# A change to a kernel

A Trainium2 kernel in Tile. Each change is traced through the code before it is run; then its result is given, and at the end why.

## The inputs

From the reference program:

~~~python
D_MODEL = 1024
BATCH = 1
SEQ = 512
DEPTH = 2
DEC_BATCH = 1
DEC_SEQ = 32
PAST_LEN = 512
CHUNK = 64
EPS = 1e-6
D_FF = 2816
PLE_DIM = 256
N_BRANCH = 4
BRANCH_WIDTH = D_MODEL // 2
POOL_WINDOWS = (2, 4, 8, 16)
POOL_GROUPS = len(POOL_WINDOWS)
POOL_GROUP_DIM = BRANCH_WIDTH // POOL_GROUPS
POOL_HIST = max(POOL_WINDOWS) - 1
SB_HEAD_DIM = 64
SB_HEADS = BRANCH_WIDTH // SB_HEAD_DIM
SB_WIDTH = SB_HEADS * SB_HEAD_DIM
SB_BLOCK = 128
GMLP_CHUNK = 128
GMLP_GROUPS = 4
GMLP_GROUP_DIM = BRANCH_WIDTH // GMLP_GROUPS
GLA_HEADS = 4
GLA_DK = BRANCH_WIDTH // (2 * GLA_HEADS)
GLA_DV = BRANCH_WIDTH // GLA_HEADS
GLA_GATE_RANK = 16
GLA_GATE_NORMALIZER = 16.0
IN_SPLITS = (BRANCH_WIDTH,
             SB_WIDTH, SB_WIDTH, SB_WIDTH,
             BRANCH_WIDTH, BRANCH_WIDTH,
             GLA_HEADS * GLA_DK, GLA_HEADS * GLA_DK,
             GLA_HEADS * GLA_DV, GLA_GATE_RANK,
             GLA_HEADS * GLA_DV,
             N_BRANCH * D_MODEL)
~~~

The reference program's inputs, by name, type and shape:

~~~text
x_prompt: float32 [1, 512, 1024]
x_sample: float32 [1, 32, 1024]
p_prompt: float32 [2, 1, 512, 256]
p_sample: float32 [2, 1, 32, 256]
cache_sb_k: float32 [2, 1, 512, 8, 64]
cache_sb_v: float32 [2, 1, 512, 8, 64]
state_pool: float32 [2, 1, 15, 512]
state_gla: float32 [2, 1, 4, 64, 128]
norm_ffn1: float32 [2, 1024]
ffn1_w1: float32 [2, 1024, 2816]
ffn1_w3: float32 [2, 1024, 2816]
ffn1_w2: float32 [2, 2816, 1024]
norm_mix: float32 [2, 1024]
w_in: float32 [2, 1024, 8720]
pool_w: float32 [2, 4, 128, 128]
pool_scale: float32 [2, 512]
sb_q_norm: float32 [2, 64]
sb_k_norm: float32 [2, 64]
gmlp_ws: float32 [2, 4, 128, 128]
gmlp_b: float32 [2, 4, 128]
gla_wa2: float32 [2, 16, 256]
gla_ba: float32 [2, 256]
gla_out_norm: float32 [2, 128]
w_branch: float32 [2, 4, 512, 1024]
w_out: float32 [2, 1024, 1024]
norm_ffn2: float32 [2, 1024]
ffn2_w1: float32 [2, 1024, 2816]
ffn2_w3: float32 [2, 1024, 2816]
ffn2_w2: float32 [2, 2816, 1024]
norm_ple: float32 [2, 1024]
ple_w_gate: float32 [2, 1024, 1024]
ple_w_proj: float32 [2, 256, 1024]
~~~

## The kernel

This version passes the check below. Parts that the changes do not touch are left out, as marked.

~~~python
from contextlib import ExitStack
import numpy as np
import concourse.bass as bass
import concourse.tile as tile
from concourse import mybir
from concourse._compat import with_exitstack
F32 = mybir.dt.float32
F32R = mybir.dt.float32r
BF16 = mybir.dt.bfloat16
U8 = mybir.dt.uint8
AF = mybir.ActivationFunctionType
ALU = mybir.AluOpType
D = 1024
S = 512
NS = 32
T = S + NS
HT = T // 2
DEPTH = 2
DFF = 2816
BW = 512
PLE = 256
EPS = 1e-6
GC = 0.7978845608028654
FF_PARTS = ((0, 8), (8, 8), (16, 6))
QUAD = ("a22", "a11", "s1", "s3", "a12", "s2", "s4")
FF_PARTS7 = ((0, 4), (4, 6), (10, 6), (16, 6))
OFF = dict(xp=0, q=512, k=1024, v=1536, gu=2048, gv=2560, lq=3072, lk=3328, lv=3584,
           la=4096, lr=4112, g0=4624)
BRANCHES = (0, 2, 3, 1)
LEVELS = (32, 16, 8, 4, 2, 1)
TW = 320
RAW_BUFS, W_BUFS, S_BUFS, T_BUFS = 3, 12, 57, 14
def shape_constants():
    i = np.arange(128)
    ident = np.eye(128)
    m1024 = np.full((128, 128), 1.0 / 1024)
    bd64 = (i[:, None] // 64 == i[None, :] // 64) / 64.0
    m128 = np.full((128, 128), 1.0 / 128)
# ... lines 39 to 43 left out
    blk = np.zeros((8, 128, 128))
    order = [32, 16, 8, 4, "pre", 2, 1, "suf"]
    tp, t = i[:, None], i[None, :]
    for n, h in enumerate(order):
        c0 = t // 64 * 64
        if h == "pre":
            on = (tp >= c0) & (tp <= t)
        elif h == "suf":
            on = (tp > t) & (tp < c0 + 64)
        else:
            mid = t // (2 * h) * (2 * h) + h
            on = np.where(t >= mid, (tp >= mid) & (tp <= t), (tp > t) & (tp < mid))
        blk[n] = on / 16.0
    blk = blk.transpose(1, 0, 2).reshape(128, 1024)
    inv = np.broadcast_to(1.0 / (np.arange(16) + 1.0), (128, 16))
# ... lines 59 to 66 left out
class Weights:
    def __init__(self, nc, raw_p, w_p):
        self.nc, self.raw_p, self.w_p = nc, raw_p, w_p
        self.chunks, self.jobs = [], []
        self.n_dma = self.n_split = self.live = 0
        self.raw_live = 0
        self.late = None
    def chunk(self, src, k0, nk, n0, ncols):
        step = max(1, 1024 // (nk * 128)) * 128
        hs = []
        for c in range(0, ncols, step):
            w = min(step, ncols - c)
            ck = dict(src=src, k0=k0, nk=nk, n0=n0 + c, n=w, left=1, raw=None, queued=False)
            job = dict(ck=ck, c=0, w=w, uses=2 * max(1, w // 128), hi=None, lo=None, queued=False, cks=[ck],
                       slots=1 if w < 128 else 2, kind=None)
            hs += [(job, o) for o in range(0, w, 128)]
        return hs
    def quad(self, src, n0):
        c0, c1 = [dict(src=src, n0=n0, nk=8, n=128, first=b, left=1, raw=None, queued=False) for b in ("a22", "a11")]
        js = {name: dict(cks=[c1] if name in ("a11", "s3") else [c0, c1] if name == "s2" else [c0], of=(c0, c1),
                         slots=1, uses=1, hi=None, lo=None, queued=False, kind=name) for name in QUAD}
        return {name: (j, 0) for name, j in js.items()}
    def block(self, ck, name):
        n0 = ck["n0"] + 128 * (int(name[1]) - 1)
        return ck["src"].rearrange("(k p) n -> p k n", p=128)[:, int(name[2]) - 1::2, n0:n0 + 128]
    def load_blocks(self, ck, raw):
        self.nc.sync.dma_start(out=raw[:, 4:8], in_=self.block(ck, "a21"))
        self.nc.sync.dma_start(out=raw[:, 0:4], in_=self.block(ck, ck["first"]))
        self.nc.gpsimd.dma_start(out=raw[:, 4:8], in_=self.block(ck, ck["first"]), accum_op=ALU.add)
    def order(self, h):
        job = h[0]
        if not job["queued"]:
            job["queued"] = True
            self.jobs.append(job)
            for ck in job["cks"]:
                if not ck["queued"]:
                    ck["queued"] = True
                    self.chunks.append(ck)
    def load(self):
        while self.n_dma < len(self.chunks) and self.raw_live < RAW_BUFS:
            ck = self.chunks[self.n_dma]
            raw = self.raw_p.tile([128, ck["nk"], ck["n"]], F32, tag="raw", name="raw")
            ck["raw"] = raw
            self.raw_live += 1
            self.n_dma += 1
            if "first" in ck:
                self.load_blocks(ck, raw)
                continue
            src = ck["src"][ck["k0"] * 128:(ck["k0"] + ck["nk"]) * 128, ck["n0"]:ck["n0"] + ck["n"]]
            self.nc.sync.dma_start(out=raw, in_=src.rearrange("(k p) n -> p k n", p=128))
    def done_with(self, ck):
        ck["left"] -= 1
        if ck["left"] == 0:
            ck["raw"] = False
            self.raw_live -= 1
        self.load()
    def slot(self, nk, w, name="w"):
        return self.w_p.tile([128, nk, w], F32R, tag="w", name=name)
    def split_next(self, lower=None):
        job = self.jobs[self.n_split]
        self.n_split += 1
        for ck in job["cks"]:
            while ck["raw"] is None:
                self.load()
        self.live += job["slots"]
        if job["kind"]:
            self.split_operand(job)
            return
        w = job["w"]
        if w < 128:
            both = self.slot(ck["nk"], 2 * w)
            hi, lo = both[:, :, 0:w], both[:, :, w:2 * w]
        else:
            both = hi = self.slot(ck["nk"], w, "hi")
            lo = self.slot(ck["nk"], w, "lo")
        src = ck["raw"][:, :, job["c"]:job["c"] + job["w"]]
        self.nc.scalar.copy(hi, src)
        self.finish()
        def low():
            (lower or self.nc.vector).tensor_tensor(out=lo, in0=src, in1=hi.bitcast(F32), op=ALU.subtract)
            self.done_with(ck)
        self.late = (job, low)
        job["hi"], job["lo"] = both, lo
    def split_operand(self, job):
        name, (c0, c1) = job["kind"], job["of"]
        both = self.slot(8, 128)
        hi, lo = both[:, 0:4], both[:, 4:8]
        v = self.nc.vector
        c = c1 if name in ("a11", "s3") else c0
        raw = c["raw"]
        src = raw[:, 4:8] if name in ("s1", "s2", "s3") else raw[:, 0:4]
        if name == "s2":
            v.tensor_tensor(out=src, in0=src, in1=c1["raw"][:, 0:4], op=ALU.add)
            self.done_with(c1)
        if name == "s4":
            v.tensor_tensor(out=src, in0=src, in1=raw[:, 4:8], op=ALU.add)
        self.nc.scalar.copy(hi, src)
        self.finish()
        def low():
            v.tensor_tensor(out=lo, in0=src, in1=hi.bitcast(F32), op=ALU.subtract)
            if name == "a22":
                self.nc.sync.dma_start(out=src, in_=self.block(c0, "a12"))
            if name == "s4":
                self.done_with(c0)
        self.late = (job, low)
        job["hi"], job["lo"] = hi, lo
    def finish(self):
        if self.late is not None:
            (_, low), self.late = self.late, None
            low()
    def pump(self, n=1):
        self.load()
        for _ in range(n):
            if self.n_split < len(self.jobs) and self.live + self.jobs[self.n_split]["slots"] <= W_BUFS:
                self.split_next()
            else:
                self.finish()
    def get(self, h):
        job, o = h
        while job["hi"] is None:
            assert self.live + self.jobs[self.n_split]["slots"] <= W_BUFS, "weight slots"
            self.split_next()
        if self.late is not None and self.late[0] is job:
            self.finish()
        return job["hi"], job["lo"], o
    def used(self, h):
        job = h[0]
        job["uses"] -= 1
        if job["uses"] == 0:
            self.live -= job["slots"]
@with_exitstack
def tile_encoder_step(ctx: ExitStack, tc: tile.TileContext, a, outs):
    nc = tc.nc
    (y_p, y_s, o_kp, o_vp, o_poolp, o_glap, o_ks, o_vs, o_pools, o_glas, o_gv) = outs
    cst = ctx.enter_context(tc.tile_pool(name="cst", bufs=1))
    lay = ctx.enter_context(tc.tile_pool(name="lay", bufs=2))
    raw_p = ctx.enter_context(tc.tile_pool(name="raw", bufs=RAW_BUFS))
    w_p = ctx.enter_context(tc.tile_pool(name="w", bufs=W_BUFS))
    s_p = ctx.enter_context(tc.tile_pool(name="s", bufs=S_BUFS))
    t_p = ctx.enter_context(tc.tile_pool(name="t", bufs=T_BUFS))
    ps_m = ctx.enter_context(tc.tile_pool(name="ps_m", bufs=4, space=bass.MemoryType.PSUM))
    ps_s = ctx.enter_context(tc.tile_pool(name="ps_s", bufs=4, space=bass.MemoryType.PSUM))
    park = tc.dram_tile([24, 128, T], F32, name="park")
    def st(name, dt=F32, w=T):
        return s_p.tile([128, w], dt, tag="S", name=name)
    def tt_(name="t", dt=F32, w=HT):
        return t_p.tile([128, TW], dt, tag="T", name=name)[:, 0:w]
    def pm():
        return ps_m.tile([128, HT], F32, tag="m", name="pm")
    side = dict(free=4)
    chains = []
    def ps1():
        side["free"] -= 1
        assert side["free"] >= 0
        return ps_s.tile([128, 512], F32, tag="s", name="ps")
    def rel(n=1):
        side["free"] += n
    def need(n):
        while side["free"] < n:
            yield "wait"
    def start(gen, front=False):
        c = dict(gen=gen, done=False)
        chains.insert(0, c) if front else chains.append(c)
        return c
    def rel_later(n=1):
        later(lambda: rel(n))
    def step(c):
        try:
            return next(c["gen"]) != "wait"
        except StopIteration:
            c["done"] = True
            chains.remove(c)
            return True
    lead = []
    def tick(n=1):
        side["hot"] = False
        for c in lead:
            if not c["done"] and step(c):
                n -= 1
        if side["hot"]:
            return
        for c in [c for c in chains if c not in lead]:
            if n <= 0:
                break
            if not c["done"] and step(c):
                n -= 1
    def drain(c):
        while not c["done"]:
            if step(c):
                continue
            for x in list(chains):
                if x is not c and not x["done"]:
                    step(x)
    W = Weights(nc, raw_p, w_p)
    NCF = a["cf"].shape[1]
    ident = cst.tile([128, 128], F32, name="ident")
    m1024 = cst.tile([128, 128], F32, name="m1024")
    bd64 = cst.tile([128, 128], F32R, name="bd64")
    m128 = cst.tile([128, 128], F32R, name="m128")
    inv = cst.tile([128, 16], F32, name="inv")
    ntri = cst.tile([128, 128], F32R, name="ntri")
    nones = cst.tile([128, 128], F32R, name="nones")
    causal = cst.tile([128, 128], BF16, name="causal")
    causal_s = cst.tile([128, 64], BF16, name="causal_s")
    ident16 = cst.tile([128, 128], BF16, name="ident16")
    masks = cst.tile([128, 7, 128], U8, name="masks")
    one = cst.tile([128, 1], F32, name="one")
    eps = cst.tile([128, 1], F32, name="eps")
# ... lines 275 to 291 left out
    def ln_set():
        if not act["ln"]:
            nc.scalar.preload_act_table_set("natural_log_exp_and_others")
            act["ln"] = True
    def ln1p(out, x, p=128):
        ln_set()
        nc.scalar.activation(out, x, AF.Ln, bias=one[0:p], scale=1.0)
    def tanh(out, x, scale):
        act["ln"] = False
        nc.scalar.activation(out, x, AF.Tanh, scale=scale)
    def tanh_half(x, w=HT):
        t = tt_("sg")[:, 0:w]
        tanh(t, x, 0.5)
        return t
    def one_more_times(out, t, x):
        nc.vector.scalar_tensor_tensor(out=out, in0=t, scalar=1.0, in1=x, op0=ALU.add, op1=ALU.mult)
    late = []
    def settle():
        fs = list(late)
        late.clear()
        for f in fs:
            f()
    later = late.append
    def split_to(hi, lo, src, now=True):
        def low():
            nc.vector.tensor_tensor(out=lo, in0=src, in1=hi.bitcast(F32), op=ALU.subtract)
        nc.scalar.copy(hi, src)
        low() if now else later(low)
    def rsqrt_of(ps, r):
        ln_set()
        nc.scalar.activation(r, ps, AF.Ln, bias=eps, scale=1.0)
        nc.scalar.activation(r, r, AF.Exp, scale=-0.5)
    def mean(ps, weights, parts):
        for j, x in enumerate(parts):
            nc.tensor.matmul(ps, lhsT=weights, rhs=x, start=j == 0, stop=j == 1)
    def hs(h):
        return slice(h * HT, (h + 1) * HT)
    def mm(ps, wh, pairs, h, first=True, last=True):
        hi, lo, o = W.get(wh)
        n = len(pairs)
        for k, (xh, xl) in enumerate(pairs):
            for j, (w, x) in enumerate(((hi, xh), (hi, xl), (lo, xh))):
                nc.tensor.matmul(ps, lhsT=w[:, k, o:o + 128], rhs=x[:, hs(h)],
                                 start=first and k == 0 and j == 0, stop=last and k == n - 1 and j == 2)
        W.used(wh)
    hook = []
    def hooked():
        if hook:
            hook.pop()()
    def unit(fn, ticks=1, pump=1):
        W.pump(pump)
        settle()
        fn()
        tick(ticks)
    def unit7(fn, pump=1):
        settle()
        W.pump(pump)
        fn()
        tick()
    class Norm:
        def __init__(self, x, gain):
            self.x, self.gain = x, gain
            self.acc = self.r = None
            self.out = [None] * 8
        def update(self, m, h):
            s = hs(h)
            if self.out[m] is None:
                self.out[m] = (st(f"nh{m}", F32R), st(f"nl{m}", F32R))
            hi, lo = (p[:, s] for p in self.out[m])
            xs, g = self.x[m][:, s], self.gain[:, m:m + 1]
            nc.scalar.mul(hi, xs, g)
            later(lambda: nc.vector.scalar_tensor_tensor(out=lo, in0=xs, scalar=g, in1=hi.bitcast(F32),
                                                         op0=ALU.mult, op1=ALU.subtract))
            self.square(m, s)
        def square(self, m, s):
            xs = self.x[m][:, s]
            if self.acc is None:
                self.acc = st("acc")
            if m == 0:
                nc.scalar.square(self.acc[:, s], xs)
            else:
                q = tt_("sq")
                nc.scalar.square(q, xs)
                eng = nc.gpsimd if m < 7 else nc.vector
                eng.tensor_tensor(out=self.acc[:, s], in0=self.acc[:, s], in1=q, op=ALU.add)
        def stats(self):
            self.r = st("r")
            for h in (0, 1):
                assert side["free"] > 0
                ps = ps1()
                nc.tensor.matmul(ps[:, 0:HT], lhsT=m1024, rhs=self.acc[:, hs(h)], start=True, stop=True)
                rsqrt_of(ps[:, 0:HT], self.r[:, hs(h)])
                rel()
            self.acc = None
        def scale(self, ps, h):
            u = tt_("u")
            self.scale_to(u, ps, h)
            return u
        def scale_to(self, out, ps, h):
            nc.vector.tensor_tensor(out=out, in0=ps, in1=self.r[:, hs(h)], op=ALU.mult)
    class PreNorm(Norm):
        def __init__(self, x, gain):
            super().__init__(x, gain)
            self.y = [[None] * 4, [None] * 4]
            self.last = None
            self.sums = [None] * 4
        def update(self, m, h):
            s = hs(h)
            if m < 7:
                self.square(m, s)
                return
            q = tt_("sq")
            nc.scalar.square(q, self.x[m][:, s])
            self.last = lambda: nc.vector.tensor_tensor(out=self.acc[:, s], in0=self.acc[:, s], in1=q, op=ALU.add)
        def finish(self):
            f, self.last = self.last, None
            f()
        def stats(self, h):
            if self.r is None:
                self.r = st("r")
            assert side["free"] > 0
            ps = ps1()
            nc.tensor.matmul(ps[:, 0:HT], lhsT=m1024, rhs=self.acc[:, hs(h)], start=True, stop=True)
            rsqrt_of(ps[:, 0:HT], self.r[:, hs(h)])
            rel()
            if h == 1:
                self.acc = None
        def normalise(self, h, ks):
            s = hs(h)
            low = None
            for m in ks:
                if self.out[m] is None:
                    self.out[m] = (st(f"nh{m}", F32R), st(f"nl{m}", F32R))
                if self.y[h][m // 2] is None:
                    self.y[h][m // 2] = st("y")
                hi, lo = (p[:, s] for p in self.out[m])
# ... lines 428 to 432 left out
                def low(hi=hi, lo=lo, y=y, g=g):
                    nc.vector.scalar_tensor_tensor(out=lo, in0=y, scalar=g, in1=hi.bitcast(F32),
                                                   op0=ALU.mult, op1=ALU.subtract)
            low()
        def combine(self):
            self.minus = lay.tile([128, 8], F32, tag="minus", name="minus")
            nc.vector.tensor_scalar(self.minus, self.gain, -1.0, None, op0=ALU.mult)
            for j in range(4):
# ... lines 441 to 447 left out
                sa, sb = st("sa"), st("sb")
                t1 = sa[:, 0:HT]
                nc.scalar.mul(t1, d[:, 0:HT], g)
                b12 = tt_("b12")
                nc.scalar.mul(b12, y2[:, 0:HT], g)
                yield
                b22 = y2[:, HT:T]
                stt = nc.vector.scalar_tensor_tensor
                stt(out=sa[:, HT:T], in0=b22, scalar=m2, in1=t1, op0=ALU.mult, op1=ALU.subtract)
                nc.scalar.copy(ha, sa)
                stt(out=sb[:, 0:HT], in0=b22, scalar=g2, in1=b12, op0=ALU.mult, op1=ALU.subtract)
                stt(out=sb[:, HT:T], in0=d[:, HT:T], scalar=m2, in1=t1, op0=ALU.mult, op1=ALU.add)
                nc.scalar.copy(hb, sb)
                yield
                for h_, l_, s_ in ((ha, la, sa), (hb, lb, sb)):
                    nc.vector.tensor_tensor(out=l_, in0=s_, in1=h_.bitcast(F32), op=ALU.subtract)
                yield
        def block(self, name):
            if name[0] == "b":
                m0, s = {"b11": (0, 0), "b21": (1, 0), "b22": (1, 1)}[name]
                return [[p[:, hs(s)] for p in self.out[2 * j + m0]] for j in range(4)]
            i = int(name[1]) - 1
            return [[p[:, hs(i % 2)] for p in self.sums[j][i // 2]] for j in range(4)]
    def run_tail(n, fn, norm):
        order = [(m, h) for m in range(n - 2) for h in (0, 1)] + [(m, h) for h in (0, 1) for m in (n - 2, n - 1)]
        if isinstance(norm, PreNorm):
            for m, h in order[:-1]:
                if (m, h) == (6, 1):
                    def begin():
                        norm.stats(0)
                        norm.normalise(0, range(0, 2))
                    hook.append(begin)
                unit7(lambda: fn(m, h))
                if (m, h) == (7, 0):
                    later(norm.finish)
            settle()
            norm.normalise(0, range(2, 6))
            W.pump(1)
            fn(*order[-1])
            norm.finish()
            tick(1)
            norm.normalise(0, range(6, 8))
            return
        for m, h in order:
            unit7(lambda: fn(m, h))
        if norm is not None:
            mid[:] = [0, norm.stats]
    mid = [0, None]
    def middle(place=0):
        if mid[1] is not None and mid[0] == place:
            f, mid[1] = mid[1], None
            f()
    plan = []
    for L in range(DEPTH):
        pl = {}
        def ffn_plan(key, w1, w3, w2, parts):
            p1, p3, p2 = [], [], []
            for (f0, nf) in parts:
                for f in range(f0, f0 + nf, 2):
                    c3 = W.chunk(w3, 0, 8, f * 128, 256)
                    p3 += c3
                    if parts is FF_PARTS7 and f0 > 0:
                        q = W.quad(w1, f * 128)
                        p1 += [q, None]
                        for x in [q[n] for n in QUAD[:-1]] + [c3[0], q["s4"], c3[1]]:
                            W.order(x)
                        continue
                    c1 = W.chunk(w1, 0, 8, f * 128, 256)
                    p1 += c1
                    for x in (c1[0], c3[0], c1[1], c3[1]):
                        W.order(x)
                w = []
                for m in range(0, 8, 2):
                    w += W.chunk(w2, f0, nf, m * 128, 256)
                for x in w:
                    W.order(x)
                p2.append(w)
            pl[key] = (p1, p3, p2)
        def z_plan(key, off, n):
            w_in = a["w_in"][L]
            res = []
            c = off
            while c < off + n:
                w = min(256, off + n - c)
                res += W.chunk(w_in, 0, 8, c, w)
                c += w
            for x in res:
                W.order(x)
            pl[key] = res
        ffn_plan("ffn1", a["ffn1_w1"][L], a["ffn1_w3"][L], a["ffn1_w2"][L], FF_PARTS if L == 0 else FF_PARTS7)
        for key, n in (("xp", 512), ("la", 16), ("lq", 256), ("lk", 256), ("lv", 512), ("gv", 512), ("gu", 512),
                       ("lr", 512), ("q", 512), ("k", 512), ("v", 512)):
# ... lines 540 to 546 left out
        for j in range(33):
            if j < 32:
                W.order(gts[j])
            if j > 0:
                W.order(brs[j - 1])
        pl["gates"] = (gts, brs)
        wo = []
        for m in range(0, 8, 2):
            wo += W.chunk(a["w_out"][L], 0, 8, m * 128, 256)
        for x in wo:
            W.order(x)
        pl["w_out"] = wo
        ffn_plan("ffn2", a["ffn2_w1"][L], a["ffn2_w3"][L], a["ffn2_w2"][L], FF_PARTS7)
        pg = []
        for m in range(0, 8, 2):
# ... lines 562 to 567 left out
        plan.append(pl)
    def ffn(p, x, norm, nxt):
        p1, p3, p2 = p
        for part, (f0, nf) in enumerate(FF_PARTS):
# ... lines 572 to 595 left out
            if last:
                norm.out = None
                ln_set()
            def d_unit(m, h):
                ps = pm()
                mm(ps, p2[part][m], act, h)
                nc.vector.scalar_tensor_tensor(out=x[m][:, hs(h)], in0=ps, scalar=0.25, in1=x[m][:, hs(h)],
                                               op0=ALU.mult, op1=ALU.add)
                if last:
                    nxt.update(m, h)
            if last:
                run_tail(8, d_unit, nxt)
            else:
                for m in range(8):
                    for h in (0, 1):
                        unit(lambda: d_unit(m, h))
    def ffn7(p, x, norm, nxt, at_end=None):
        p1, p3, p2 = p
        act = {}
        def half_done(f, h, t, ps, sign=1.0):
            if f not in act:
                act[f] = (st("ah", F32R), st("al", F32R))
            if sign > 0:
                nc.vector.tensor_tensor(out=t, in0=t, in1=ps, op=ALU.mult)
            else:
                nc.vector.scalar_tensor_tensor(out=t, in0=t, scalar=-1.0, in1=ps, op0=ALU.mult, op1=ALU.mult)
            split_to(act[f][0][:, hs(h)], act[f][1][:, hs(h)], t, False)
        def silu(c, sign=1.0):
            t = tt_("sg")
            tanh(t, c, 0.5 * sign)
            later(lambda: one_more_times(t, t, c))
            return t
        def other(f, h, t, sign=1.0):
            ps = pm()
            mm(ps, p3[f], norm.out, h)
            later(lambda: half_done(f, h, t, ps, sign))
        def first(h):
            tiles = [pm(), pm(), pm()]
            ws = [W.get(x) for x in (p1[0], p3[0], p1[1], p3[1])]
            for k in range(8):
                xh, xl = norm.out[k]
                for ps, (hi, lo, o) in zip(tiles, ws):
                    for j, (w, z) in enumerate(((hi, xh), (lo, xh), (hi, xl))):
                        nc.tensor.matmul(ps, lhsT=w[:, k, o:o + 128], rhs=z[:, hs(h)], start=k == 0 and j == 0,
                                         stop=k == 7 and j == 2)
                if k == 3 and h == 0:
                    norm.stats(1)
            if h == 0:
                norm.normalise(1, range(0, 4))
            for x in (p1[0], p3[0], p1[1]):
                W.used(x)
            t = silu(tiles[0])
            t2 = silu(tiles[2])
            later(lambda: half_done(0, h, t, tiles[1]))
            return t2
        def product(ps, w, b, first=True):
            hi, lo, _ = W.get(w)
            for j, (xh, xl) in enumerate(norm.block(b)):
                for i, (u, z) in enumerate(((hi, xh), (hi, xl), (lo, xh))):
                    nc.tensor.matmul(ps, lhsT=u[:, j, :], rhs=z, start=first and j == 0 and i == 0,
                                     stop=j == 3 and i == 2, skip_group_check=not first)
            W.used(w)
        def pair(f):
            q = p1[f]
            v = {}
            def begin(name, w, b, copy):
                v[name] = pm()
                product(v[name], q[w], b)
                if copy:
                    v[copy] = tt_(copy)
                    nc.scalar.copy(v[copy], v[name])
            def q6():
                begin("b", "s2", "t2", None)
                def add():
                    nc.vector.tensor_tensor(out=v["b"], in0=v["b"], in1=v["as"], op=ALU.add)
                    nc.vector.tensor_tensor(out=v["e"], in0=v["b"], in1=v["es"], op=ALU.add)
                later(add)
            def w3():
                v["g"] = pm()
                mm(v["g"], p3[f], norm.out, 0)
            def p2_():
                product(v["a"], q["a12"], "b21", first=False)
                t = silu(v["a"])
                later(lambda: half_done(f, 0, t, v["g"]))
            def p7():
                product(v["b"], q["s3"], "t3", first=False)
                def add():
                    nc.vector.tensor_tensor(out=v["es"], in0=v["b"], in1=v["es"], op=ALU.add)
                    v["t22"] = silu(v["es"], -1.0)
                later(add)
            def p3_():
                product(v["e"], q["s4"], "b22", first=False)
                v["t12"] = silu(v["e"])
            def p4():
                product(v["b"], q["a22"], "t4", first=False)
                v["t21"] = silu(v["b"], -1.0)
            unit7(lambda: begin("a", "a11", "b11", "as"))
            unit7(lambda: begin("e", "s1", "t1", "es"))
            unit7(q6)
            unit7(w3)
            unit7(p2_)
            unit7(p7, 0)
            unit7(p3_)
            unit7(lambda: other(f, 1, v["t12"]))
            unit7(p4, 0)
            unit7(lambda: other(f + 1, 0, v["t21"], -1.0))
            unit7(lambda: other(f + 1, 1, v["t22"], -1.0))
        for part, (f0, nf) in enumerate(FF_PARTS7):
            last = part == len(FF_PARTS7) - 1
            if part == 0:
                for h in (0, 1):
                    settle()
                    t2 = first(h)
                    unit7(lambda: other(1, h, t2))
                    if h == 0:
                        norm.normalise(1, range(4, 8))
                for f in range(2, nf):
                    if f == nf - 2:
                        c_sums = start(norm.combine(), front=True)
                    for h in (0, 1):
                        def f_unit():
                            ps = pm()
                            mm(ps, p1[f], norm.out, h)
                            t = silu(ps)
                            W.pump(1)
                            tick()
                            other(f, h, t)
                        unit7(f_unit)
            else:
                if part == 1:
                    drain(c_sums)
                for f in range(f0, f0 + nf, 2):
                    pair(f)
            if last:
                norm.out = norm.sums = None
                ln_set()
                if at_end:
                    start(at_end)
            def d_unit(m, h):
                ps = pm()
                mm(ps, p2[part][m], [act[f] for f in range(f0, f0 + nf)], h)
                if (m, h) == (0, 0):
                    settle()
                nc.vector.scalar_tensor_tensor(out=x[m][:, hs(h)], in0=ps, scalar=0.25, in1=x[m][:, hs(h)],
                                               op0=ALU.mult, op1=ALU.add)
                if last:
                    nxt.update(m, h)
            if last:
                run_tail(8, d_unit, nxt)
            else:
                for m in range(8):
                    for h in (0, 1):
                        unit7(lambda: d_unit(m, h), h if part == 0 else 1 if m or h else 0)
            act.clear()
    def col_vec(dst, src, n):
        nc.gpsimd.dma_start(out=dst, in_=src.rearrange("(k p) -> p k", p=128))
    def first_vector(L):
        v = dict(norm_ffn1=lay.tile([128, 8], F32, tag="norm_ffn1", name="norm_ffn1"))
        col_vec(v["norm_ffn1"], a["norm_ffn1"][L], 8)
        return v
    def layer_vectors(L, v):
        for nm in ("norm_mix", "norm_ffn2", "norm_ple"):
            v[nm] = lay.tile([128, 8], F32, tag=nm, name=nm)
            col_vec(v[nm], a[nm][L], 8)
        v["pool_scale"] = lay.tile([128, 4], F32, tag="pool_scale", name="pool_scale")
        col_vec(v["pool_scale"], a["pool_scale"][L], 4)
        for nm in ("sb_q_norm", "sb_k_norm"):
            v[nm] = lay.tile([128, 1], F32, tag=nm, name=nm)
            for j in (0, 64):
                nc.gpsimd.dma_start(out=v[nm][j:j + 64, :], in_=a[nm][L].rearrange("(p o) -> p o", o=1))
        v["on"] = lay.tile([128, 1], F32, tag="on", name="on")
        col_vec(v["on"], a["gla_out_norm"][L], 1)
        v["wa"] = lay.tile([33, 256], F32, tag="wa", name="wa")
        for g in (0, 16):
            nc.gpsimd.dma_start(out=v["wa"][g:g + 16, :], in_=a["gla_wa2"][L])
        nc.gpsimd.dma_start(out=v["wa"][32:33, :], in_=a["gla_ba"][L].rearrange("(o n) -> o n", o=1))
    def mixing_vectors(L, v):
# ... lines 773 to 780 left out
        for j in range(2):
            t, b = st("blkf"), st("blk", F32R)
            c0 = NCF - 1024 + 512 * j
            nc.gpsimd.dma_start(out=t[:, 0:512], in_=a["cf"][:, c0:c0 + 512])
            fs.append((b, t))
            v["blk"].append(b[:, 0:512].rearrange("p (l t) -> p l t", l=4))
# ... lines 787 to 791 left out
    def wm_chain(L, v):
# ... lines 793 to 804 left out
        rel()
    def transposed(src, dst, t0, n, rel=rel):
        yield from need(1)
        ps = ps1()
        for g, s in enumerate(src):
            nc.tensor.transpose(ps[0:n, g * 128:(g + 1) * 128], s[:, t0:t0 + n], ident)
        nc.scalar.copy(dst[0:n, 0:128 * len(src)], ps[0:n, 0:128 * len(src)])
        rel()
    def mixing(L, v, x, norm, nxt):
        pl = plan[L]
        def zs(key, epilogue, ticks=2):
            for i in range(len(pl[key])):
                for h in (0, 1):
                    def fn():
                        ps = pm()
                        mm(ps, pl[key][i], norm.out, h)
                        middle()
                        epilogue(i, h, ps)
                    unit(fn, ticks)
        start(mixing_vectors(L, v))
        xp = [st("xp") for _ in range(4)]
        def to(dst):
            return lambda i, h, ps: norm.scale_to(dst[i][:, hs(h)], ps, h)
# ... lines 828 to 887 left out
        v["qg"] = lay.tile([128, 1], F32, tag="qg", name="qg")
        nc.vector.tensor_scalar(v["qg"], v["sb_q_norm"], 0.125, None, op0=ALU.mult)
        v["onh"] = lay.tile([128, 1], F32, tag="onh", name="onh")
# ... lines 891 to 895 left out
        def la_unit(h):
            ps = pm()
            both, _, _ = W.get(pl["la"][0])
            for kt in range(8):
                for j in range(2):
                    nc.tensor.matmul(ps[0:32, :], lhsT=both[:, kt, :], rhs=norm.out[kt][j][:, hs(h)],
                                     start=kt == 0 and j == 0, stop=kt == 7 and j == 1)
            W.used(pl["la"][0])
            nc.vector.tensor_tensor(out=la[0:32, hs(h)], in0=ps[0:32, :], in1=norm.r[0:32, hs(h)], op=ALU.mult)
# ... lines 905 to 915 left out
        def uppers(x, h):
            return x.rearrange("p (b u h) -> p b u h", u=2, h=h)[:, :, 1, :]
# ... lines 918 to 1129 left out
                    def end(g=g, rs=rs):
                        for hf in (0, 1):
                            nc.vector.scalar_tensor_tensor(out=o[g][:, hs(hf)], in0=o[g][:, hs(hf)], scalar=v["onh"],
                                                           in1=rs[hf], op0=ALU.mult, op1=ALU.mult)
                        nc.vector.tensor_tensor(out=o[g], in0=o[g], in1=lrs[g], op=ALU.mult)
                        lrs[g] = None
                        nc.gpsimd.dma_start(out=park[12 + g], in_=o[g])
                        o[g] = None
# ... lines 1138 to 1142 left out
        def gelu_to(dst):
            def ep(i, h, ps):
                u = norm.scale(ps, h)
                t = tt_("ge")
                nc.scalar.activation(t, u, AF.Square, scale=0.044715 ** 0.5)
                def inner():
                    one_more_times(t, t, u)
                    tanh(t, t, GC)
                    nc.scalar.mul(u, u, 0.5)
                    later(lambda: one_more_times(dst[i][:, hs(h)], t, u))
                later(inner)
            return ep
# ... lines 1155 to 1157 left out
        def gvt_chain():
            for i in range(5):
                n = 128 if i < 4 else 32
                gvt[i] = st("gvt")
                yield from transposed(gv, gvt[i], i * 128, n, rel_later)
                yield
            nc.gpsimd.dma_start(out=o_gv[L, 0], in_=gvt[4][0:32, 0:512])
            gv.clear()
# ... lines 1166 to 1194 left out
        def lr_ep(i, h, ps):
            if lrs[i] is None:
                lrs[i] = st("lrs")
            u = norm.scale(ps, h)
            t = tanh_half(u)
            later(lambda: one_more_times(lrs[i][:, hs(h)], t, u))
# ... lines 1201 to 1209 left out
                def square():
                    t, hi, lo = tt_("sq"), tt_("sqh", F32R), tt_("sql", F32R)
                    nc.scalar.square(t, d)
                    split_to(hi, lo, t, False)
                    sq.extend((hi, lo))
# ... lines 1215 to 1233 left out
        def kout_chain():
            for i in range(5):
                n = 128 if i < 4 else 32
                kt = st("kt")
                yield from transposed(k, kt, i * 128, n)
                dst = o_kp[L, 0, i * 128:i * 128 + n] if i < 4 else o_ks[L, 0]
                nc.gpsimd.dma_start(out=dst.rearrange("t h d -> t (h d)"), in_=kt[0:n, 0:512])
                yield
# ... lines 1242 to 1251 left out
        def vt_chain():
            for i in range(5):
                t0 = i * 128 if i < 4 else 416
                vt[i] = st("vt")
                yield from transposed(vT, vt[i], t0, 128)
                if i < 4:
                    nc.gpsimd.dma_start(out=o_vp[L, 0, t0:t0 + 128].rearrange("t h d -> t (h d)"), in_=vt[i][:, 0:512])
                else:
                    nc.gpsimd.dma_start(out=o_vs[L, 0].rearrange("t h d -> t (h d)"), in_=vt[i][96:128, 0:512])
                yield
            vT.clear()
        y_sb = [None] * 4
        class Softplus:
            def __init__(self, z, w, alloc):
                self.z, self.w, self.alloc, self.done = z, w, alloc, False
                self.l = alloc("spl", F32, w)[:, 0:w]
                later(lambda: nc.vector.scalar_tensor_tensor(out=self.l, in0=z, scalar=-1.0, in1=z,
                                                             op0=ALU.mult, op1=ALU.max))
            def outer(self):
                nc.vector.scalar_tensor_tensor(out=self.l, in0=self.z, scalar=0.0, in1=self.l,
                                               op0=ALU.max, op1=ALU.add)
                self.done = True
            def split(self):
                hi, lo = self.alloc("sph", F32R, self.w), self.alloc("spo", F32R, self.w)
                split_to(hi[:, 0:self.w], lo[:, 0:self.w], self.l, False)
                self.l = None
                return hi, lo
        log_jobs = []
        def run_logs():
            ln_set()
            for j in log_jobs:
                nc.scalar.activation(j.l, j.l, AF.Exp, scale=-1.0)
            for j in log_jobs:
                ln1p(j.l, j.l)
                later(j.outer)
            log_jobs.clear()
        BANK = ((0, 0), (1, 0), (2, 0), (1, 384))
        WID = (512, 512, 256)
        def sb_sample():
            def past(name, f):
                t = st("past")
                nc.gpsimd.dma_start(out=t[:, 0:512].rearrange("p (b c) -> p b c", b=4),
                                    in_=a[name][L, 0, :, 2 * f:2 * f + 2, :].rearrange("(b p) h d -> p b (h d)", p=128))
                return t
# ... lines 1296 to 1393 left out
                def low():
                    nc.vector.tensor_tensor(out=kk[o, 0:512], in0=ks, in1=kk[r, 0:512].bitcast(F32), op=ALU.subtract)
                    for p in (r, o):
                        nc.vector.tensor_tensor(out=ql[p, 0:512], in0=qs, in1=qq[r, 0:512].bitcast(F32),
                                                op=ALU.subtract)
# ... lines 1399 to 1468 left out
                def weigh(aw):
                    for t in aw:
                        nc.scalar.activation(t, t, AF.Exp)
# ... lines 1472 to 1508 left out
        def pairs(b):
            for f in range(4):
                p = (st("yh", F32R), st("yl", F32R))
                split_to(p[0], p[1], ys[b][f], b > 0)
                ys[b][f] = p
# ... lines 1514 to 1516 left out
        def gate_unit(u):
            i, b, m, h = seq[u]
            pg = pm()
            mm(pg, gts[i * 8 + m], norm.out, h)
            t = norm.scale(pg, h)
            tanh(t, t, 0.5)
            gate[u] = t
# ... lines 1524 to 1556 left out
        norm.out = None
# ... lines 1558 to 1560 left out
        def o_unit(m, h):
            ps = pm()
            mm(ps, pl["w_out"][m], mpair, h)
            hooked()
            nc.vector.scalar_tensor_tensor(out=x[m][:, hs(h)], in0=ps, scalar=0.5, in1=x[m][:, hs(h)],
                                           op0=ALU.mult, op1=ALU.add)
            nxt.update(m, h)
        ln_set()
        run_tail(8, o_unit, nxt)
    def ple(L, v, x, norm, nxt):
        pg_w, pp_w = plan[L]["ple"]
        fin = nxt is None
        def fn(m, h):
            pg, pp = pm(), pm()
            mm(pg, pg_w[m], norm.out, h)
# ... lines 1576 to 1598 left out
    def store_y(x, tiles, half):
        for i in tiles:
            n = 128 if i < 4 else 32
            t = st("yt")
            yield from transposed(x[half * 4:half * 4 + 4], t, i * 128, n)
            dst = y_p[0, i * 128:i * 128 + n] if i < 4 else y_s[0]
            nc.sync.dma_start(out=dst[:, half * 512:(half + 1) * 512], in_=t[0:n, 0:512])
            yield
    ppair = []
    def p_chain(L):
        def dst(f, ps, p2):
            p = (st("ph", F32R), st("pl", F32R))
            t = st("pt")
            nc.scalar.copy(t[:, 0:512], ps)
            nc.scalar.copy(t[:, 512:544], p2[:, 0:32])
            split_to(p[0], p[1], t)
            ppair.append(p)
# ... lines 1616 to 1652 left out
        norm = Norm(x, v["norm_ffn1"])
        sums = tt_("sums")
        def sum_squares(c):
            junk = st("junk")
            for t, n, j in [(tok[b][c], 128, 4 * c + b) for b in range(4)] + [(toks[c], 32, 8 + c)]:
                t, out, acc = t[0:n, 0:512], junk[0:n, 0:512], sums[0:n, j:j + 1]
                if c == 0:
                    nc.vector.scalar_tensor_tensor(out=out, in0=t, scalar=1.0, in1=t, op0=ALU.mult, op1=ALU.mult,
                                                   accum_out=acc)
                else:
                    nc.scalar.activation(out, t, AF.Square, accum_out=acc)
# ... lines 1664 to 1718 left out
_INS = ['x_prompt', 'x_sample', 'p_prompt', 'p_sample', 'cache_sb_k', 'cache_sb_v', 'state_pool', 'state_gla',
# ... lines 1720 to 1722 left out
_OUTS = [((1, 512, 1024), 'float32'), ((1, 32, 1024), 'float32'),
# ... lines 1724 to 1727 left out
def kernel(**inputs):
# ... lines 1729 to 1737 left out
    for name, arr in feed.items():
        arrays[f"in_{name}_dram"] = arr
        args[name] = nc.dram_tensor(f"in_{name}_dram", arr.shape, _mybir.dt.from_np(arr.dtype), kind="ExternalInput").ap()
    outs = []
    for i, (shape, dtype) in enumerate(_OUTS):
        dt = _mybir.dt.from_np(_np.dtype(dtype))
        outs.append(nc.dram_tensor(f"out_{i}_dram", shape, dt, kind="ExternalOutput").ap())
# ... lines 1745 to 1749 left out
~~~

## The check

Each version is built for the chip and then run in the instruction-level simulator with its race detector on. The run must end, and the outputs must be finite and agree with the reference within bounds. A version can fail by a data race, a semaphore race, a deadlock, NaN or inf, wrong values, a read of memory that it has not written, or a refusal by the build. The simulator fills memory that was never written with NaN and refuses most reads of bytes that still belong to an earlier tile. Tile gives a tile its slot at its first write; tiles of one tag take their slots in the order in which the code first writes them, while other ready work may be reordered; a deadlock over slots is found when the kernel is built.

## Change 1, to the kernel above

~~~diff
--- before.py
+++ after.py
@@ -23,6 +23,8 @@
 GC = 0.7978845608028654
 FF_PARTS = ((0, 8), (8, 8), (16, 6))
 QUAD = ("a22", "a11", "s1", "s3", "a12", "s2", "s4")
+BOTH = ((0, "a22"), (0, "a11"), (0, "s1"), (0, "s3"), (0, "s2"), (1, "a11"), (0, "a12"), (0, "s4"),
+        (1, "a22"), (1, "s1"), (1, "s3"), (1, "s2"), (1, "a12"), (1, "s4"))
 FF_PARTS7 = ((0, 4), (4, 6), (10, 6), (16, 6))
 OFF = dict(xp=0, q=512, k=1024, v=1536, gu=2048, gv=2560, lq=3072, lk=3328, lv=3584,
            la=4096, lr=4112, g0=4624)
@@ -82,17 +84,10 @@
             hs += [(job, o) for o in range(0, w, 128)]
         return hs
     def quad(self, src, n0):
-        c0, c1 = [dict(src=src, n0=n0, nk=8, n=128, first=b, left=1, raw=None, queued=False) for b in ("a22", "a11")]
-        js = {name: dict(cks=[c1] if name in ("a11", "s3") else [c0, c1] if name == "s2" else [c0], of=(c0, c1),
-                         slots=1, uses=1, hi=None, lo=None, queued=False, kind=name) for name in QUAD}
+        c0, c1 = [dict(src=src, k0=0, nk=8, n0=n0 + c, n=128, left=1, raw=None, queued=False) for c in (0, 128)]
+        js = {name: dict(cks=[c0, c1] if name[0] == "s" else [(c0, c1)[int(name[1]) - 1]], of=(c0, c1), slots=1, uses=1,
+                         hi=None, lo=None, queued=False, kind=name) for name in QUAD}
         return {name: (j, 0) for name, j in js.items()}
-    def block(self, ck, name):
-        n0 = ck["n0"] + 128 * (int(name[1]) - 1)
-        return ck["src"].rearrange("(k p) n -> p k n", p=128)[:, int(name[2]) - 1::2, n0:n0 + 128]
-    def load_blocks(self, ck, raw):
-        self.nc.sync.dma_start(out=raw[:, 4:8], in_=self.block(ck, "a21"))
-        self.nc.sync.dma_start(out=raw[:, 0:4], in_=self.block(ck, ck["first"]))
-        self.nc.gpsimd.dma_start(out=raw[:, 4:8], in_=self.block(ck, ck["first"]), accum_op=ALU.add)
     def order(self, h):
         job = h[0]
         if not job["queued"]:
@@ -106,14 +101,11 @@
         while self.n_dma < len(self.chunks) and self.raw_live < RAW_BUFS:
             ck = self.chunks[self.n_dma]
             raw = self.raw_p.tile([128, ck["nk"], ck["n"]], F32, tag="raw", name="raw")
+            src = ck["src"][ck["k0"] * 128:(ck["k0"] + ck["nk"]) * 128, ck["n0"]:ck["n0"] + ck["n"]]
+            self.nc.sync.dma_start(out=raw, in_=src.rearrange("(k p) n -> p k n", p=128))
             ck["raw"] = raw
             self.raw_live += 1
             self.n_dma += 1
-            if "first" in ck:
-                self.load_blocks(ck, raw)
-                continue
-            src = ck["src"][ck["k0"] * 128:(ck["k0"] + ck["nk"]) * 128, ck["n0"]:ck["n0"] + ck["n"]]
-            self.nc.sync.dma_start(out=raw, in_=src.rearrange("(k p) n -> p k n", p=128))
     def done_with(self, ck):
         ck["left"] -= 1
         if ck["left"] == 0:
@@ -152,20 +144,17 @@
         both = self.slot(8, 128)
         hi, lo = both[:, 0:4], both[:, 4:8]
         v = self.nc.vector
-        c = c1 if name in ("a11", "s3") else c0
-        raw = c["raw"]
-        src = raw[:, 4:8] if name in ("s1", "s2", "s3") else raw[:, 0:4]
-        if name == "s2":
-            v.tensor_tensor(out=src, in0=src, in1=c1["raw"][:, 0:4], op=ALU.add)
-            self.done_with(c1)
-        if name == "s4":
-            v.tensor_tensor(out=src, in0=src, in1=raw[:, 4:8], op=ALU.add)
+        a11, a12, a21, a22 = (c["raw"] and c["raw"][:, e::2, :] for c in (c0, c1) for e in (0, 1))
+        src, add = dict(a11=(a11, None), a12=(a12, None), a22=(a22, None), s1=(a22, a21), s3=(a21, a11),
+                        s2=(a11, a22), s4=(a12, a11))[name]
+        if add is not None:
+            v.tensor_tensor(out=src, in0=src, in1=add, op=ALU.add)
+            if name == "s2":
+                self.done_with(c1)
         self.nc.scalar.copy(hi, src)
         self.finish()
         def low():
             v.tensor_tensor(out=lo, in0=src, in1=hi.bitcast(F32), op=ALU.subtract)
-            if name == "a22":
-                self.nc.sync.dma_start(out=src, in_=self.block(c0, "a12"))
             if name == "s4":
                 self.done_with(c0)
         self.late = (job, low)
@@ -468,8 +457,8 @@
                 return [[p[:, hs(s)] for p in self.out[2 * j + m0]] for j in range(4)]
             i = int(name[1]) - 1
             return [[p[:, hs(i % 2)] for p in self.sums[j][i // 2]] for j in range(4)]
-    def run_tail(n, fn, norm):
-        order = [(m, h) for m in range(n - 2) for h in (0, 1)] + [(m, h) for h in (0, 1) for m in (n - 2, n - 1)]
+    def run_tail(n, fn, norm, first=(0, 1)):
+        order = [(m, h) for m in range(n - 2) for h in (first if m == 0 else (0, 1))] + [(m, h) for h in (0, 1) for m in (n - 2, n - 1)]
         if isinstance(norm, PreNorm):
             for m, h in order[:-1]:
                 if (m, h) == (6, 1):
@@ -504,6 +493,13 @@
             p1, p3, p2 = [], [], []
             for (f0, nf) in parts:
                 for f in range(f0, f0 + nf, 2):
+                    if parts is FF_PARTS7 and f0 > 0 and f - f0 == 0:
+                        qs = W.quad(w1, f * 128), W.quad(w3, f * 128)
+                        p1 += [qs[0], None]
+                        p3 += [qs[1], None]
+                        for j, name in BOTH:
+                            W.order(qs[j][name])
+                        continue
                     c3 = W.chunk(w3, 0, 8, f * 128, 256)
                     p3 += c3
                     if parts is FF_PARTS7 and f0 > 0:
@@ -655,8 +651,66 @@
                     nc.tensor.matmul(ps, lhsT=u[:, j, :], rhs=z, start=first and j == 0 and i == 0,
                                      stop=j == 3 and i == 2, skip_group_check=not first)
             W.used(w)
+        def pair2(f):
+            qs = p1[f], p3[f]
+            vs = {}, {}
+            t = {}
+            def begin(i, name, w, b, copy):
+                v = vs[i]
+                v[name] = pm()
+                product(v[name], qs[i][w], b)
+                if copy:
+                    v[copy] = tt_(copy)
+                    nc.scalar.copy(v[copy], v[name])
+            def third(i):
+                begin(i, "b", "s2", "t2", None)
+                v = vs[i]
+                def add():
+                    nc.vector.tensor_tensor(out=v["b"], in0=v["b"], in1=v["as"], op=ALU.add)
+                    nc.vector.tensor_tensor(out=v["e"], in0=v["b"], in1=v["es"], op=ALU.add)
+                later(add)
+            def on(i, name, w, b):
+                product(vs[i][name], qs[i][w], b, first=False)
+            def last22(i):
+                v = vs[i]
+                nc.vector.tensor_tensor(out=v["es"], in0=v["b"], in1=v["es"], op=ALU.add)
+                if i == 0:
+                    t["22"] = silu(v["es"], -1.0)
+                else:
+                    half_done(f + 1, 1, t["22"], v["es"])
+            def a4():
+                on(0, "a", "a12", "b21")
+                t["11"] = silu(vs[0]["a"])
+            def a5():
+                on(0, "b", "s3", "t3")
+                later(lambda: last22(0))
+            def a6():
+                on(0, "e", "s4", "b22")
+                t["12"] = silu(vs[0]["e"])
+            def a7():
+                on(0, "b", "a22", "t4")
+                t["21"] = silu(vs[0]["b"], -1.0)
+            def b4():
+                on(1, "a", "a12", "b21")
+                later(lambda: half_done(f, 0, t["11"], vs[1]["a"]))
+            def b5():
+                on(1, "b", "s3", "t3")
+                later(lambda: last22(1))
+            def b6():
+                on(1, "e", "s4", "b22")
+                later(lambda: half_done(f, 1, t["12"], vs[1]["e"]))
+            def b7():
+                on(1, "b", "a22", "t4")
+                later(lambda: half_done(f + 1, 0, t["21"], vs[1]["b"]))
+            for fn in (lambda: begin(0, "a", "a11", "b11", "as"), lambda: begin(0, "e", "s1", "t1", "es"),
+                       lambda: third(0), lambda: begin(1, "a", "a11", "b11", "as"), a4, a6, a5,
+                       lambda: begin(1, "e", "s1", "t1", "es"), lambda: third(1), a7, b4, b5, b6, b7):
+                unit7(fn)
         def pair(f):
             q = p1[f]
+            if isinstance(p3[f], dict):
+                pair2(f)
+                return
             v = {}
             def begin(name, w, b, copy):
                 v[name] = pm()
@@ -734,18 +788,19 @@
             def d_unit(m, h):
                 ps = pm()
                 mm(ps, p2[part][m], [act[f] for f in range(f0, f0 + nf)], h)
-                if (m, h) == (0, 0):
+                if (m, h) == (0, halves[0]):
                     settle()
                 nc.vector.scalar_tensor_tensor(out=x[m][:, hs(h)], in0=ps, scalar=0.25, in1=x[m][:, hs(h)],
                                                op0=ALU.mult, op1=ALU.add)
                 if last:
                     nxt.update(m, h)
+            halves = (1, 0) if part else (0, 1)
             if last:
-                run_tail(8, d_unit, nxt)
+                run_tail(8, d_unit, nxt, halves)
             else:
                 for m in range(8):
-                    for h in (0, 1):
-                        unit7(lambda: d_unit(m, h), h if part == 0 else 1 if m or h else 0)
+                    for h in halves if m == 0 else (0, 1):
+                        unit7(lambda: d_unit(m, h), h if part == 0 else 1 if m or h == halves[1] else 0)
             act.clear()
     def col_vec(dst, src, n):
         nc.gpsimd.dma_start(out=dst, in_=src.rearrange("(k p) -> p k", p=128))
~~~

### Trace

1. The diff, in order.
 - `BOTH` is a new order of 14 operands for two quads.
 - `quad` makes two plain 128-column chunks; `block` and `load_blocks`, with the accumulating DMA, go. `load` writes a raw tile with one sync DMA.
 - `split_operand` takes a11, a12, a21, a22 as strided raw views and adds in place.
 - `run_tail` gets `first`, the half order for m=0.
 - `ffn_plan` makes `w1` and `w3` quads where `f - f0 == 0` in parts after the first.
 - `pair2` is new: tags `m` (PSUM, 4), `T` (14), `S` for act; `pair` dispatches to it.
 - The d units use `halves = (1, 0) if part else (0, 1)`, and the in-unit settle moves to `(0, halves[0])`.

2. Do the views name the right blocks? c0 is columns n0..n0+127 and c1 the next 128; `e::2` picks k parity. The generator gives c0 even, c0 odd, c1 even, c1 odd, which is a11, a12, a21, a22, the same blocks as the removed `block`. The sums are s1 = a22+a21, s3 = a21+a11, s2 = a11+s1, s4 = a12+s2, as before. VectorE takes strided SBUF operands, and all start at partition 0. Closed.

3. Does raw loading stall? The `BOTH` chunk order is q0.c1, q0.c0, q1.c0, q1.c1. Three are live; `s2` of q0 releases c1, then q1.c1 loads before `(1, "a22")` is split. The while loop in `split_next` therefore ends. At `s2` the DMA of the next raw tile is emitted before the late low of `s3`, which reads c1. A tile's release depends on all its accessors, and that low follows at once in `finish()` without needing the DMA. No cycle appears.

4. Can an in-place add overtake a pending low? `split_operand` emits the add before `self.finish()`. In `QUAD`, a22 is followed by a11 and a12 by s2, so both lows are out before s1 or s4. In `BOTH`, `(0, "a12"), (0, "s4")`, `(1, "a22"), (1, "s1")` and `(1, "a12"), (1, "s4")` are adjacent. Only a `finish` between them, from a full pump or a matching get, would save the value.

5. Slot count between part 1 and part 2, from pair(8) with 9 slots live. Its pumps leave 10 live at the d units, five w2 jobs split. Unit (0,1) pumps 0. (0,0): 12, then 10 after the use. (1,0): 12. (1,1): full, then 10. (2,0): 12, the last w2 job. (2,1): full, then 10. From (3,0) each unit splits one single-slot job: a22, a11, s1, s3, s2, (1)a11, then a12 at (6,0) with 11 live and s4 at (6,1) with 12. No pump is refused between the last two, and the gets ask for w2 jobs. So `a12 += s2` is emitted before `lo = src - hi` of a12, and hi+lo of a12 becomes s4. Inside `pair2` each of the first four units splits one and uses one, 10 to 11 to 10, so (1)a12 and (1)s4 are adjacent too. This gives finite wrong products.

6. PSUM in `pair2`. q0 takes a, e, b and q1 takes a: four tiles. `begin(1, "e", ...)` needs the slot of q0.a, whose last reader, `one_more_times`, was queued at `a4` and settled at `a6`. q1.b needs q0.e, read last in the settle before `a5`. At `a7` the live tiles are q0.b, q1.a, q1.e, q1.b. Four fit, with no cycle.

7. Signs and T tiles. For f+1 both the silu result and the `w3` result are negated, so a plain `half_done` product is positive. The copies as and es twice plus four silu results make 8 of 14. Closed.

8. Half order in the d units. Does the first d unit read act data that is already written? The first d unit in parts 1 to 3 is now (0, 1). With nf=6, `pair2` serves only f == f0; the last pair of the part, f0+4, is the old `pair`, whose last unit is `unit7(lambda: other(f + 1, 1, v["t22"], -1.0))`. It queues `half_done(f+1, 1, ...)`.

9. Hand trace with part 1: f0=4, last pair f=8, so f+1=9.
 - The last pair unit runs the mm into ps and queues `half_done(9, 1)`.
 - `unit7(d_unit(0, 1))` starts with `settle()`. It copies and clears the list and runs `half_done(9, 1)`, which multiplies t and calls `split_to(..., False)`: hi of half 1 is copied, and the low is appended to the new list.
 - `W.pump(0)` only loads.
 - `d_unit` calls `mm(ps, p2[1][0], [act[4..9]], 1)`. At k=5, j=1 it reads `x[:, hs(1)]` of the `al` tile of act[9].
 - Only afterwards comes `if (m, h) == (0, halves[0]): settle()`, which emits the low writing that half.

10. Could those bytes have been written earlier? `act[9]` is created in `half_done(9, 0)`, and its low wrote only `[:, hs(0)]`, 272 columns. `act.clear()` after each part means a fresh tile from `st("al", F32R)`. In the version before, the first d unit was (0,0), whose low comes out in the opening settle, and the half-1 low came out in the inner settle before d_unit(0,1). The order (1, 0) would suit a part whose last unit is `b7`, on half 0, but `b7` is in the first pair. No tick or pump lies between the opening settle and the mm. So the matmul is traced before any writer of its bytes exists: a dependency on a later write is not made, and TensorE reads the previous occupant's data in a tag S slot, or NaN.

11. The last part has the same fault through `run_tail(8, d_unit, nxt, halves)`, first unit (0, 1), with the act of f=21. Neither place hangs on slot counts.

12. Weighing. Step 5 gives finite wrong values visible only in outputs. Step 9 is certain on every schedule and is met at the first d unit of part 1, in ffn2 of layer 0, as a read of bytes that the `al` tile never received. The forecast is that the run stops on that read; NaN or wrong outputs are the lesser alternatives.

Verdict before the run: it reads memory that it has not written, or goes out of bounds (chance of passing: 2 in 100).

### Result

The version read memory that it had not written, or went out of bounds.

~~~text
RuntimeError: Attempt to read data for sbuf tensor al_14741 (id: 1578) accessed memory that's potentially conflicting with
  - al_13271 (line 200, id: 1425)
~~~

## Why change 1 failed

Another version passed the same check. Against the failing version:

~~~diff
--- before.py
+++ after.py
@@ -23,8 +23,8 @@
 GC = 0.7978845608028654
 FF_PARTS = ((0, 8), (8, 8), (16, 6))
 QUAD = ("a22", "a11", "s1", "s3", "a12", "s2", "s4")
-BOTH = ((0, "a22"), (0, "a11"), (0, "s1"), (0, "s3"), (0, "s2"), (1, "a11"), (0, "a12"), (0, "s4"),
-        (1, "a22"), (1, "s1"), (1, "s3"), (1, "s2"), (1, "a12"), (1, "s4"))
+BOTH = ((0, "a22"), (0, "a11"), (0, "s1"), (0, "s3"), (0, "s2"), (1, "a11"), (0, "a12"), (1, "a22"),
+        (0, "s4"), (1, "s1"), (1, "s3"), (1, "a12"), (1, "s2"), (1, "s4"))
 FF_PARTS7 = ((0, 4), (4, 6), (10, 6), (16, 6))
 OFF = dict(xp=0, q=512, k=1024, v=1536, gu=2048, gv=2560, lq=3072, lk=3328, lv=3584,
            la=4096, lr=4112, g0=4624)
@@ -493,7 +493,7 @@
             p1, p3, p2 = [], [], []
             for (f0, nf) in parts:
                 for f in range(f0, f0 + nf, 2):
-                    if parts is FF_PARTS7 and f0 > 0 and f - f0 == 0:
+                    if parts is FF_PARTS7 and f0 > 0 and f - f0 != 2:
                         qs = W.quad(w1, f * 128), W.quad(w3, f * 128)
                         p1 += [qs[0], None]
                         p3 += [qs[1], None]
~~~

`halves = (1, 0) if part else (0, 1)` makes (0, 1) the first down unit of a part. Under `f - f0 == 0` the part's last pair is still the old `pair`, ending in `other(f + 1, 1, v["t22"], -1.0)`, which queues `half_done(f + 1, 1, ...)`.

The first down unit's opening `settle()` runs it: hi is copied, but `split_to(..., False)` queues the low again. Then `mm(..., 1)` reads half 1 of the last `al`, and only afterwards does `settle()` under `(m, h) == (0, halves[0])` write it. The tile's only write so far is half 0, so its half-1 bytes still belong to the slot's earlier tile: `al_14741` against `al_13271`. Which part and layer is not named; likely part 1 of the first `ffn7`.

Old order (0, 0) first protected these lines, because the inner settle wrote the low before (0, 1).

The repair's `f - f0 != 2` makes the last pair `pair2`. It ends in `b7` on half 0; the half-1 low of `f + 1` is out at `b7`'s opening settle, and that of `f` at the first down unit's opening settle, before its `mm`. That cures the fault.

The deciding rule is the code's trace order, with the checker's refusal of bytes of an earlier tile. A chip would be harmed: no writer precedes the matmul, so it multiplies stale data (not run).

The trace in hindsight. Steps 8 to 10 decided it: the read of half 1 before its low. This statement is false. Step 10: "No tick or pump lies between the opening settle and the mm"; `unit7` calls `W.pump(pump)` there, with 0, which only loads, as step 9 says. The finding stands.

The second fault of steps 4 and 5 follows from the code: `s4` adds into `a12` before the pending low, and likewise (1) `s1` into `a22`. Its d-unit counts recount as given; the starting 9 live slots were asserted. The run stopped without reporting it (not run). The passing `BOTH` puts another operand between each such pair, so it lacks that fault. The result settles that the build completed, not the doubts about values.

To carry over. When a change reverses the order in which a consumer takes halves while stores of low parts are deferred, check for each producer that can come last which half's low is still queued at the consumer's first read.
